# A change to a kernel

A Trainium2 kernel in raw Bass. Each change is traced through the code before it is run; then its result is given, and at the end why.

## The inputs

From the reference program:

~~~python
D_MODEL = 2048
BATCH = 1
SEQ = 256
DEPTH = 1
CHUNK = 64
PLE_DIM = 256
EPS = 1e-6
ATT_HEAD_DIM = 64
ATT_WIDTH = D_MODEL // 2
ATT_HEADS = ATT_WIDTH // ATT_HEAD_DIM
BAND_CHUNKS = 9
MAX_REL_DIST = 256
GLA_HEADS = 4
GLA_WIDTH = D_MODEL // 2
GLA_DV = GLA_WIDTH // GLA_HEADS
GLA_KEY_WIDTH = GLA_WIDTH // 2
GLA_DK = GLA_KEY_WIDTH // GLA_HEADS
GLA_GATE_RANK = 16
GLA_GATE_TAU = 16.0
MIX_WIDTH = ATT_WIDTH + GLA_WIDTH
IN_SPLITS = (ATT_WIDTH, ATT_WIDTH, ATT_WIDTH,
             GLA_KEY_WIDTH, GLA_KEY_WIDTH,
             GLA_WIDTH, GLA_WIDTH,
             GLA_GATE_RANK)
IN_PROJ_WIDTH = sum(IN_SPLITS)
D_FF = 5632
CONV_WIDTH = 3
HEAD_DIM = 64
A_Q_HEADS = 16
A_KV_HEADS = 4
A_GROUP = A_Q_HEADS // A_KV_HEADS
WINDOW = 128
B_HEADS = 16
BLOCK = 128
D_FF_2 = ((8 * D_MODEL // 3 + 255) // 256) * 256
A_Q_W = A_Q_HEADS * HEAD_DIM
A_KV_W = A_KV_HEADS * HEAD_DIM
B_W = B_HEADS * HEAD_DIM
IN_WIDTH = sum(IN_SPLITS_2)
_drawn_inputs = setup_inputs
def setup_inputs(seed=0):
    out = dict(first_inputs(seed))
    for name, value in second_inputs(seed + 1).items():
        if name != "x":
            out[name + "_2"] = value
    return out
def setup_inputs(seed=0):
    import zlib
    import numpy as np
    out = dict(_drawn_inputs(seed))
    spreads = {}
    factors = {'b_ffn_conv': 3.537,
     'norm_ple_w': 6.219,
     'norm_mix_g_2': 5.25,
     'sink_logits_2': 34.841,
     'norm_ffn_g_2': 4.071,
     'norm_final_g_2': 7.633}
    for name, (base, spread) in spreads.items():
        noise = np.random.default_rng([zlib.crc32(name.encode()), seed]).standard_normal(out[name].shape)
        drawn = base * np.exp(spread * noise) if base else spread * noise
        out[name] = __import__('jax').numpy.asarray(drawn.astype(out[name].dtype))
    for name, factor in factors.items():
        out[name] = (out[name] * factor).astype(out[name].dtype)
    return out
~~~

## The kernel

This version passes the check below. Parts that the changes do not touch are left out, as marked.

~~~python
from contextlib import ExitStack
import concourse.bass as bass
from concourse import mybir
F32 = mybir.dt.float32
F32R = mybir.dt.float32r
ACT = mybir.ActivationFunctionType
ALU = mybir.AluOpType
AXX = mybir.AxisListType.X
P = 128
T = 256
TB = T // P
D = 2048
KT = D // P
NT = 512
EPS = 1e-6
RING = 4
CHUNK_KT = 2
HD = 64
HEADS = 16
PAIRS = HEADS // 2
MAX_REL = 256
ATT_W = HEADS * HD
GLA_HEADS = 4
GLA_DK = 128
GLA_DV = 256
GLA_KW = GLA_HEADS * GLA_DK
GLA_W = GLA_HEADS * GLA_DV
RANK = 16
TAU = 16.0
LOOK = 64
QA1, KA1, VA1 = 0, ATT_W, 2 * ATT_W
QG1 = 3 * ATT_W
# ... lines 33 to 36 left out
FF = 5632
FKT = FF // P
# ... lines 39 to 42 left out
QB2, KB2, VB2 = 1536, 2560, 3584
GATES2 = 4608
C_IN1 = 0
C_OUT1 = C_IN1 + GATE1 // NT * 8
C_UP1 = C_OUT1 + D // NT * 8
C_DOWN1 = C_UP1 + 2 * FF // NT * 8
# ... lines 49 to 67 left out
G_X1 = 0
# ... lines 69 to 76 left out
N_IN1, N_F1, N_PLE, N_END1, N_IN2, N_F2, N_END2 = range(7)
# ... lines 78 to 80 left out
R_TILES = (10, 11)
GATE_SLOT, UP_SLOT, LOG_SLOT, DECAY_SLOT, GTURN_SLOT = 12, 15, 18, 24, 28
# ... lines 83 to 85 left out
W_TILE, S_TILE, IN2_TILES = 3, 9, 17
WINDOW_SLOTS = tuple(range(6, 38, 4))
STICK_TURN = 40
STICK_SLOTS = tuple(range(2, 34, 4))
TURN_IN, SECOND, WEIGHTS, WEIGH = -2, 1, 4, 6
def pair_at(starts, s):
    return starts.index(s) if s in starts else None
def banks(p):
    return 2 * (p % 2), 2 * (p % 2) + 1
# ... lines 95 to 102 left out
SCORES_FREE = 3 * P
SINK_FREE = SCORES_FREE + 4
NEG = -1e30
MASKED = -3e38
def pair(v, p):
    return v[p] if isinstance(v, tuple) else v
def two_blocks_kernel(nc, x, p, norm_mix_w, w_in, rel_bias, w_gate_up, b_gate, gla_norm_w, w_out, norm_ffn_w,
# ... lines 110 to 112 left out
    with ctx:
        def sem(name):
            return ctx.enter_context(nc.semaphore(name))
        place = [nc.sbuf_base + (-nc.sbuf_base) % 64]
        def sb(name, shape, dt=F32, at=None):
            size = 4
            for n in shape[1:]:
                size *= n
            size += -size % 64
            if at is None:
                at = place[0]
                place[0] += size
            else:
                ends.append(at + size)
            return nc.alloc_sbuf_tensor_at(name, shape, dt, offset=at)
# ... lines 128 to 136 left out
        A = sb("A", [P, KT, 2, T], F32R)
        AH, AL = A[:, :, 0, :], A[:, :, 1, :]
        WR = sb("WR", [P, RING, CHUNK_KT, NT])
        WH = sb("WH", [P, RING, CHUNK_KT, NT], F32R)
        WL = sb("WL", [P, RING, CHUNK_KT, NT], F32R)
        junk = sb("junk", [P, NT])
# ... lines 143 to 150 stand in the diff
        base = place[0] + (-place[0]) % 512
        assert stationary % 2048 == 0 and base % 512 == 0
        P1 = sb("P1", [P, TB, R_TILES[0] * NT], at=base)
        o1 = base + TB * R_TILES[0] * NT * 4
        late_a = base + QK_TILES[0] * NT * 4 + NT * 4
        late_b = late_a + R_TILES[0] * NT * 4
        LG = sb("LG", [P, TB, GLA_KW], at=late_a)
# ... lines 158 to 173 stand in the diff
        KI = sb("KI", [P, GLA_HEADS, T], at=o2 + 12288)
        ST = sb("ST", [P, 3, GLA_HEADS, GLA_DV], at=o2 + 16384)
        WGS = sb("WGS", [P, KT * 2 * RANK + P - 2 * RANK], F32R, at=o2 + 28672)
        wg_halves = WGS[:, 0:KT * 2 * RANK].rearrange("p (k h n) -> p k h n", h=2, n=RANK)
# ... lines 178 to 195 left out
        BL = sb("BL", [P, FKT, T], F32R, at=base + FKT * T * 4)
# ... lines 197 to 199 left out
        DG = sb("DG", [P, TB, P], at=o3 + 8192)
# ... lines 201 to 212 left out
        PQ = sb("PQ", [P, TB, GATES2], at=base)
# ... lines 214 to 225 left out
        rmax2 = sb("rmax2", [P, HEADS, 2], at=late_gates + 6656)
        sk = sb("sk", [P, HEADS], at=o4 + 32768)
        dist = sb("dist", [P, 2 * P], at=o4 + 32960)
        QK3 = sb("QK3", [P, PAIRS, 2, T], at=stationary + 16384)
# ... lines 230 to 236 stand in the diff
        ML = sb("ML", [P, KT, T], F32R, at=base + 16384)
        assert max(ends) <= nc.sbuf_usable_end, (max(ends), nc.sbuf_usable_end)
        acc = ctx.enter_context(nc.psum_tensor("acc", [P, 2, TB, NT], F32))
        tp = ctx.enter_context(nc.psum_tensor("tp", [P, 4, NT], F32))
        def acc_bank(n):
            return acc[:, n // 2, n % 2, :]
        w_loaded = [sem(f"w_loaded{s}") for s in range(RING)]
        hi_done, lo_done, chunk_used = sem("hi_done"), sem("lo_done"), sem("chunk_used")
        acc_free = [sem("acc_free0"), sem("acc_free1")]
        turned, turned_hi, turned_lo = sem("turned"), sem("turned_hi"), sem("turned_lo")
        x_in = [sem(f"x_in{n}") for n in range(KT // CHUNK_KT)]
        x_scaled, squared, sums, mean, root, inv_ready = (
            sem("x_scaled"), sem("squared"), sem("sums"), sem("mean"), sem("root"), sem("inv_ready"))
        norm_first, norms_in, convs_in, masks, mask_step = sem("norm_first"), sem("norms_in"), sem("convs_in"), sem("masks"), sem("mask_step")
        bias_in, bias_masked = sem("bias_in"), sem("bias_masked")
        qk_turned, qk_copied, qk_copied_v = sem("qk_turned"), sem("qk_copied"), sem("qk_copied_v")
# ... lines 253 to 257 left out
        gate_in, gate_pad, gate_hi, gate_lo, gate_pe, gate_v = (
            sem("gate_in"), sem("gate_pad"), sem("gate_hi"), sem("gate_lo"), sem("gate_pe"), sem("gate_v"))
        gla_in, logit_full, logit_step, softplus, la_done = (
            sem("gla_in"), sem("logit_full"), sem("logit_step"), sem("softplus"), sem("la_done"))
# ... lines 262 to 265 left out
        at_full, at_zero, at_copied, at_masked = sem("at_full"), sem("at_zero"), sem("at_copied"), sem("at_masked")
# ... lines 267 to 269 left out
        p_in, vec_turned, vec_ready = sem("p_in"), sem("vec_turned"), sem("vec_ready")
        u_low, u_ready, inv_spread, inv_row_full, inv_row_done = (
            sem("u_low"), sem("u_ready"), sem("inv_spread"), sem("inv_row_full"), sem("inv_row_done"))
        c_init, tap1, conv_done, gelu_done, h_ready, h_hi, h_lo = (
            sem("c_init"), sem("tap1"), sem("conv_done"), sem("gelu_done"),
            sem("h_ready"), sem("h_hi"), sem("h_lo"))
        hb_turned, hb_hi, hb_lo, g_mul = sem("hb_turned"), sem("hb_hi"), sem("hb_lo"), sem("g_mul")
        fw_in, sk_in, kd_done, sink_set = sem("fw_in"), sem("sk_in"), sem("kd_done"), sem("sink_set")
        o_full, o_hi, o_lo = sem("o_full"), sem("o_hi"), sem("o_lo")
        z_full, m_done, z_read, ez_done, ln_done, sp_done, arg_full, a_done, stick_pv = (
            sem("z_full"), sem("m_done"), sem("z_read"), sem("ez_done"), sem("ln_done"), sem("sp_done"),
            sem("arg_full"), sem("a_done"), sem("stick_pv"))
        def slices_of(count):
# ... lines 283 to 290 stand in the diff
        def evacuated(n):
            return acc_free[n % 2], A_IN1 + n // 2 + 1
# ... lines 293 to 298 stand in the diff
        def wide(v, shape):
            return v.to_broadcast(shape)
        def rows(w, kt, cols):
            return w[kt * P:(kt + CHUNK_KT) * P, cols].rearrange("(a p) n -> p a n", p=P)
# ... lines 303 to 305 left out
        def _(sp):
# ... lines 307 to 314 left out
            def load_narrow(w, kt, cols, base, j, it, per):
# ... lines 316 to 318 left out
                sp.dma_start(WR[:, n % RING].rearrange("p a (b n) -> p (a b) n", n=T),
                             w[kt * P:(kt + 4) * P, cols].rearrange("(a p) n -> p a n", p=P)
                             ).then_inc(w_loaded[n % RING], 16)
# ... lines 322 to 324 left out
            def plain(w, base, n0, n1):
                with sp.Fori(n0, n1) as n:
                    tile(w, n * NT, KT, base, 0, n, 8)
            sp.dma_start(norm_rows[0:KT, :], by_row(norm_mix_w)).then_inc(norm_first, 16)
            def load_x(n):
# ... lines 330 to 336 stand in the diff
                if n > 1:
                    load_x(n)
                load(w_in, CHUNK_KT * n, slice(QG1, QG1 + NT), C_IN1, n)
            def queries_and_keys(n, i):
                for q in range(KT // CHUNK_KT):
                    j = C_IN1 + 8 * n + q
                    sp.wait_ge(hi_done, j - RING + 1)
                    sp.wait_ge(lo_done, j - RING + 1)
# ... lines 345 to 387 left out
        def _(pool):
# ... lines 389 to 405 left out
            pool.wait_ge(x_in[2], 16)
# ... lines 407 to 412 left out
            pool.wait_ge(mask_step, 7)
            pool.memset(tri_le[0:LOOK, LOOK:P], 0.0).then_inc(masks, 1)
# ... lines 415 to 433 stand in the diff
                pool.tensor_tensor(U[:, n % 2], U[:, n % 2], wide(inv_row[:], [P, 2, T]), ALU.mult).then_inc(u_ready, 1)
            pool.wait_ge(h_lo, 1 + 2 * (FF // NT))
            pool.dma_start(pin[:], p.rearrange("(a p) n -> p a n", p=P)).then_inc(p_in, 16)
            pool.wait_ge(chunk_used, C_PROJ)
# ... lines 438 to 448 left out
            for tb in range(TB):
                for twin in range(2):
                    pool.tensor_copy(KD[:, tb, :, twin, :], PQ[:, tb, KA2:KA2 + KV_HEADS * HD]
                                     .rearrange("p (g d) -> p g d", d=HD)).then_inc(kd_done, 1)
# ... lines 453 to 455 left out
        def _(pe):
            def chunk(H, L, kt, base, j, a, first, last, it=None, per=0, into=acc):
                n = base + j
                if n:
                    pe.wait_ge(lo_done, (n if it is None else n + per * it) + 1)
# ... lines 461 to 466 stand in the diff
                        begin, end = first and k == 0, last and k == CHUNK_KT - 1
                        pe.matmul(o, H[:, kt + k, cols], WH[:, s, k], start=begin, stop=False)
                        pe.matmul(o, H[:, kt + k, cols], WL[:, s, k], start=False, stop=False)
                        mm = pe.matmul(o, L[:, kt + k, cols], WH[:, s, k], start=False, stop=end)
                mm.then_inc(chunk_used, 1)
            def tile(H, L, nk, base, j0, a, count, it=None, per=0, each=1, kt0=0, between=None, groups=None, into=acc):
# ... lines 473 to 479 stand in the diff
                        between(q)
            def turn(src, group, gs, ready=None, every=False):
                for g in gs:
                    n = group + g
                    if every:
                        pe.wait_ge(*ready(g))
                    elif ready is not None and g % 2 == 0:
                        pe.wait_ge(*ready(g // 2))
                    if n >= 4:
                        pe.wait_ge(turned_lo, n - 3)
                    for k in range(2):
                        for tb in range(TB):
                            mm = pe.transpose(tp[:, n % 4, k * T + tb * P:k * T + (tb + 1) * P],
                                              src(2 * g + k, tb), ident[:])
                    mm.then_inc(turned, 1)
            def x_cols(kt, tb):
                return X[:, tb, kt * P:(kt + 1) * P]
# ... lines 497 to 517 left out
            def half(h):
                return slice((h % 2) * HD, (h % 2 + 1) * HD)
            def scores(p, g, Q, K, k_at):
                for a, b, c in ((0, P, P), (P, T, T)):
                    for h in (2 * p, 2 * p + 1):
                        o = tp[:, banks(p)[h % 2], a:a + c]
                        mm = pe.matmul(o, Q[half(h), p, a:b], K[half(h), k_at(h), 0:c], start=True, stop=True)
                        if a:
                            mm.then_inc(s_full, 1)
            def turn_weights(p, g, B, extra=0):
                pe.wait_ge(p_scaled, 2 * g + 2)
                for h in range(2):
                    for b in range(3):
# ... lines 531 to 541 stand in the diff
                for n in range(count):
                    pe.matmul(acc_bank(2)[:, 0:P], neg_ones[:], neg_ones[:], start=True, stop=True)
            pe.wait_ge(ones_set, 1)
            keep_busy(3)
            pe.wait_ge(masks, 1)
            pe.wait_ge(norm_first, 16)
            pe.transpose(acc_bank(3)[:, 0:KT], norm_rows[0:KT, :], ident[0:KT, 0:KT]).then_inc(vec_turned, 1)
            def turn_convs(q):
# ... lines 550 to 556 left out
                for n in range(4):
                    mm = pe.transpose(acc_bank(2)[:, n * 2 * FKT:(n + 1) * 2 * FKT], conv_rows[:, n, :],
                                      ident[0:2 * FKT, 0:2 * FKT])
                mm.then_inc(vec_turned, 1)
            def x_landed(g):
                return x_in[g], 16
            def turn_next(q):
                turn_convs(q)
# ... lines 565 to 571 stand in the diff
                for b in range(4):
                    mm = pe.transpose(tp[:, bank, b * P:(b + 1) * P], block_of(b // TB, b % TB), ident[:])
                mm.then_inc(qk_turned, 1)
            def v_band(h, kb):
# ... lines 576 to 579 left out
            def gate_logits():
                pe.wait_ge(gate_lo, 1)
                for k in range(KT):
                    cols = slice(k * 2 * RANK, k * 2 * RANK + P)
                    mm = pe.matmul(tp[:, 0, :], WGS[:, cols], A[:, k].rearrange("p h t -> p (h t)"), start=(k == 0),
                                   stop=(k == KT - 1))
                mm.then_inc(gate_pe, 1)
            def gla_slot(s):
# ... lines 588 to 597 stand in the diff
                    pe.wait_ge(la_done, 1)
                    for tb in range(TB):
                        mm = pe.matmul(tp[:, tb, :], tri_gt[:], LA[:, tb, :], start=True, stop=True)
                    mm.then_inc(end_full, 1)
                elif s == DECAY_SLOT + 1:
                    for tb in range(TB):
                        for h in range(GLA_HEADS):
                            mm = pe.matmul(tp[:, 2 + h // 2, (h % 2) * T + tb * P:(h % 2) * T + (tb + 1) * P],
                                           LA[:, tb, h * P:(h + 1) * P], tri_le[:], start=True, stop=True)
                    mm.then_inc(cum_full, 1)
                elif GTURN_SLOT <= s < GTURN_SLOT + GLA_HEADS:
# ... lines 609 to 613 left out
                    for m, col in enumerate((QG_COL, KG_COL)):
                        for tb in range(TB):
                            mm = pe.transpose(tp[:, h, m * T + tb * P:m * T + (tb + 1) * P],
                                              P1[:, tb, col + h * P:col + (h + 1) * P], ident[:])
                    mm.then_inc(g_turned, 1)
                elif s in (STATE_SLOT, STATE_SLOT + 1):
# ... lines 620 to 623 left out
                    for h in range(2 * (s - STATE_SLOT), 2 * (s - STATE_SLOT) + 2):
                        for c in range(2):
                            rows_c = slice(c * LOOK, (c + 1) * LOOK)
                            mm = pe.matmul(tp[:, 2 * c + h // 2, (h % 2) * GLA_DV:(h % 2 + 1) * GLA_DV],
# ... lines 628 to 700 left out
            pe.wait_ge(o_lo, PAIRS)
            four_tiles(y1_cols, G_Y1 - 4, ZH, ZL, C_OUT1, A_OUT1, lambda n: (yg_done, n - 1), ahead=True,
                       after=turn_ahead(x_cols, G_F1, slices_of(A_OUT1), 2, 6))
            def narrow_tile(j0, a, count, it=None, between=None):
                pe.wait_ge(acc_free[a], count if it is None else count + 2 * it)
                for q in range(4):
                    n = C_UP1 + j0 + q
# ... lines 708 to 722 stand in the diff
            def both(kt):
                return A[:, kt].rearrange("p h t -> p (h t)")
            def last_groups(q):
                if q == 1:
                    turn(x_cols, G_F1, [6, 7], slices_of(A_OUT1))
                if q < 3:
                    pe.wait_ge(turned_lo, G_F1 + 2 * q + 4)
            def spread_inv(q):
                if q == 2:
                    pe.wait_ge(inv_spread, 1)
                    for tb in range(TB):
                        mm = pe.matmul(tp[:, 0, tb * P:(tb + 1) * P], neg_ones[:], DG[:, tb], start=True, stop=True)
# ... lines 735 to 775 left out
            def window_slot(s):
# ... lines 777 to 790 left out
                if p is not None:
                    pe.wait_ge(pt_copied, HEADS + 2 * p + 2)
                    weigh(p, PT2, v_window)
                q = s - STICK_TURN
                if q >= 0:
                    if q in (0, 2):
                        pe.wait_ge(o_lo, 2 * PAIRS - 1 + q // 2)
                    if q >= 4:
                        pe.wait_ge((qk_copied, qk_copied_v)[q % 2], PAIRS // 2 + 3 + (q - 4) // 2 + 1)
# ... lines 800 to 824 stand in the diff
                    arguments(p)
                p = pair_at(STICK_SLOTS, s)
                if p is not None:
                    pe.wait_ge((qk_copied, qk_copied_v)[p % 2], PAIRS // 2 + 3 + p // 2 + 1)
                    if p >= 2:
                        pe.wait_ge(o_lo, 2 * PAIRS + p - 1)
# ... lines 831 to 842 stand in the diff
            for n in range(S_TILE, IN2_TILES):
                tile(XH, XL, KT, C_IN2, 8 * n, n % 2, A_IN2 + n // 2,
                     between=lambda q: stick_slot(8 * (n - S_TILE) + q))
            pe.wait_ge(o_lo, 3 * PAIRS)
# ... lines 847 to 861 left out
            def turn_h(it, first):
                def go(q):
# ... lines 864 to 868 left out
                    for fb in range(4):
                        for tb in range(TB):
                            mm = pe.transpose(tp[:, fb // 2, (fb % 2) * T + tb * P:(fb % 2) * T + (tb + 1) * P],
# ... lines 872 to 908 left out
        def _(act):
            def hi(base, js, it=None, per=0):
                for j in js:
                    n = base + j
                    if n >= C_END:
                        continue
                    at = n if it is None else n + per * it
                    act.wait_ge(w_loaded[n % RING], 16 * landed(n) if it is None
                                else 16 * landed(n) + 16 * (per // RING) * it)
                    if it is not None or n >= RING:
                        act.wait_ge(chunk_used, at - RING + 1)
                    act.activation(WH[:, n % RING], WR[:, n % RING], ACT.Copy).then_inc(hi_done, 1)
            def turn(H, group, gs, w=None):
                for g in gs:
                    n = group + g
                    act.wait_ge(turned, n + 1)
                    if w is None:
                        last = act.activation(H[:, 2 * g:2 * g + 2, :].rearrange("p a t -> p (a t)"), tp[:, n % 4, :],
                                              ACT.Copy)
                    else:
                        for k in range(2):
                            last = act.activation(H[:, 2 * g + k, :], tp[:, n % 4, k * T:(k + 1) * T], ACT.Copy,
                                                  scale=gain(w, 2 * g + k))
                    last.then_inc(turned_hi, 1)
            def squares(ready, norm, slices=range(4)):
                for n in slices:
                    act.wait_ge(*ready(n))
                    if norm == 0 and n == 0:
                        act.wait_ge(sums_clear, 1)
                    if norm and n == 0:
                        act.wait_ge(sums, norm)
                    for tb in range(TB):
                        k = 8 * norm + 2 * n + tb
                        if k:
                            act.wait_ge(squared, k)
                        act.activation(junk[:], X[:, tb, n * NT:(n + 1) * NT], ACT.Square,
                                       accum_out=ss[:, tb, n:n + 1]).then_inc(squared, 1)
# ... lines 946 to 952 left out
            def start(base, H, group, w, ready, norm, done=0):
                for n in range(4):
                    hi_and_turn(base, 4 + n, H, group, [4 + n], w)
                    if n >= done:
                        squares(ready, norm, [n])
                if done:
                    hi(base, [8])
                sqrt_of(norm)
# ... lines 961 to 982 stand in the diff
                mid = P + extra
                act.wait_ge(s_neg, n + 1)
                if n >= 2:
# ... lines 986 to 990 left out
            def copy_weights(p, g, B):
                for h in range(2):
# ... lines 993 to 995 left out
                    act.activation(B[:, h, :], tp[:, banks(p)[h], 0:3 * P], ACT.Copy).then_inc(pt_copied, 1)
            def out_hi(H, kt, p, g):
                act.wait_ge(o_full, g + 1)
                act.activation(H[:, kt, :], tp[:, banks(p)[0], 0:T], ACT.Copy).then_inc(o_hi, 1)
            def copy_pair(Q, K, m, p, bank):
                if m % 2 == 0:
                    act.wait_ge(qk_turned, m + 1)
# ... lines 1003 to 1016 stand in the diff
                    act.wait_ge(logit_step, 4)
                    act.activation(LG[:], LG[:], ACT.Exp).then_inc(softplus, 1)
                elif s == LOG_SLOT + 1:
# ... lines 1020 to 1214 left out
            def gates(n):
                a = (S_TILE + n) % 2
                act.wait_ge(chunk_used, C_IN2 + 8 * (S_TILE + n + 1))
                if n == 4:
                    act.wait_ge(o_full, 2 * PAIRS)
                for tb in range(TB):
# ... lines 1221 to 1228 stand in the diff
                if p is not None:
                    for h in (2 * p, 2 * p + 1):
                        act.wait_ge(arg_full, h + 1)
                        act.wait_ge(o_full, 2 * PAIRS + p)
                        act.activation(SA[:, h % 2, :], tp[:, banks(p)[h % 2], 0:3 * P], ACT.Exp).then_inc(a_done, 1)
                for late in range(2):
                    p = pair_at(STICK_SLOTS, s - late)
                    if p is not None:
                        h = 2 * p + late
                        act.wait_ge(z_read, h + 1)
# ... lines 1239 to 1249 stand in the diff
            hi(C_BR, range(28, 32))
            hi_and_turn(C_BR, 32, MH, G_M2, range(4))
            hi_and_turn(C_OUT2, 4, MH, G_M2, range(4, 8))
            hi(C_OUT2, range(8, 30))
# ... lines 1254 to 1293 left out
        def _(dve):
            def lo(base, js, it=None, per=0):
                for j in js:
                    n = base + j
                    if n >= C_END:
                        continue
                    at = n if it is None else n + per * it
                    dve.wait_ge(hi_done, at + 1)
                    dve.tensor_tensor(WL[:, n % RING], WR[:, n % RING], WH[:, n % RING].bitcast(F32),
                                      ALU.subtract).then_inc(lo_done, 1)
            def turn(H, L, group, gs, w=None):
                for g in gs:
                    n = group + g
                    dve.wait_ge(turned_hi, n + 1)
                    if w is None:
                        last = dve.tensor_tensor(L[:, 2 * g:2 * g + 2, :].rearrange("p a t -> p (a t)"), tp[:, n % 4, :],
                                                 H[:, 2 * g:2 * g + 2, :].bitcast(F32).rearrange("p a t -> p (a t)"),
                                                 ALU.subtract)
                    else:
                        for k in range(2):
                            last = dve.scalar_tensor_tensor(
                                L[:, 2 * g + k, :], tp[:, n % 4, k * T:(k + 1) * T], gain(w, 2 * g + k),
                                H[:, 2 * g + k, :].bitcast(F32), ALU.mult, ALU.subtract)
                    last.then_inc(turned_lo, 1)
# ... lines 1318 to 1347 left out
            dve.memset(neg_ones[:], -1.0).then_inc(ones_set, 1)
            dve.memset(smean[:], 0.0).then_inc(acc_free[0], 1)
            dve.memset(ss[:], 0.0).then_inc(sums_clear, 1)
# ... lines 1351 to 1359 stand in the diff
                turn(AH, AL, G_X1, [n], 0)
                lo(C_IN1, [n])
            lo(C_IN1, [8])
            dve.wait_ge(vec_turned, 2)
            dve.tensor_copy(gnw[:], acc_bank(3)[:, 6 * KT:6 * KT + GLA_DV // P]).then_inc(gnw_in, 1)
            dve.tensor_copy(vec[:, KT:6 * KT], acc_bank(3)[:, KT:6 * KT]).then_inc(vec_ready, 1)
            dve.tensor_copy(vec[:, 6 * KT:], acc_bank(2)[:, 0:8 * FKT]).then_inc(acc_free[1], 1)
            dve.wait_ge(vec_ready, 2)
# ... lines 1368 to 1390 left out
            def state(c, h, bank):
# ... lines 1392 to 1395 left out
                else:
                    dve.scalar_tensor_tensor(ST[:, c, h, :], ST[:, c - 1, h, :], EB[:, h, (c + 1) * LOOK - 1:(c + 1) * LOOK],
                                             upd, ALU.mult, ALU.add).then_inc(state_done, 1)
            def gla_slot(s):
                if s == GATE_SLOT - 2:
                    dve.wait_ge(gate_hi, 1)
                    dve.tensor_tensor(WGL, WG[:], WGH.bitcast(F32), ALU.subtract).then_inc(gate_lo, 1)
                elif s == GATE_SLOT:
                    dve.wait_ge(gate_pe, 1)
# ... lines 1405 to 1412 stand in the diff
                                                 ALU.mult, ALU.add).then_inc(logit_step, 1)
                elif s == UP_SLOT + 1:
# ... lines 1415 to 1548 left out
            def up1(it, split):
                for half in range(2):
# ... lines 1551 to 1564 left out
                    dve.tensor_tensor(BL[:, rows_h, :], CV[:, 0], BH[:, rows_h, :].bitcast(F32),
                                      ALU.subtract).then_inc(h_lo, 1)
                    split([j + 7])
            with dve.Fori(0, FF // NT) as i:
                up1(i, lambda js: lo(C_UP1, js, i, 16))
            def last_down():
                lo(C_DOWN1, range(70, 81))
# ... lines 1572 to 1579 stand in the diff
                    for tb in range(TB):
                        last = dve.tensor_copy(PP[:, tb, n * NT:(n + 1) * NT], acc[:, 0, tb, :])
                    last.then_inc(acc_free[0], 1)
                lo(C_PROJ, [4 + n])
# ... lines 1584 to 1681 left out
            for s in range(8 * (IN2_TILES - S_TILE)):
# ... lines 1683 to 1686 left out
                lo(C_IN2, [8 * S_TILE + 4 + s])
                for late in range(2):
                    p = pair_at(STICK_SLOTS, s - 1 - late)
                    if p is not None:
# ... lines 1691 to 1696 stand in the diff
            lo(C_BR, range(4, 8))
            dve.wait_ge(acc_free[0], A_BR[0])
            dve.wait_ge(acc_free[1], A_BR[1])
            def merge(n, second, first=None):
                ga, gb = PG[:, :, bass.ds(n * NT, NT)], PG[:, :, bass.ds(n * NT + D, NT)]
                dve.wait_ge(chunk_used, 8 * n + (C_BR + 4))
                dve.tensor_tensor(ga, acc[:, 0] if first is None else first, ga, ALU.mult).then_inc(acc_free[0], 1)
# ... lines 1704 to 1795 left out
~~~

## The check

Each version is built for the chip and then run in the instruction-level simulator with its race detector on. The run must end, and the outputs must be finite and agree with the reference within bounds. A version can fail by a data race, a semaphore race, a deadlock, NaN or inf, wrong values, a read of memory that it has not written, or a refusal by the build. The simulator fills memory that was never written with NaN and refuses most reads of bytes that still belong to an earlier tile. The race detector takes semaphore waits and drains, with what follows from them, as order. Queue order serves between TensorE's matmuls and transposes, except in the row-tile case below; on another engine it does not order a compute instruction's write after an earlier compute instruction's read, whatever the distance. It also counts as data races, when nothing orders them, two engines on one PSUM bank and 32-partition quadrant, reads included; two matmuls from different row tiles of one tiling mode into one bank and quadrant; and two Pool instructions in which different Q7 cores both read or both write the same 16 partitions, the cores being counted from each operand's start partition. A wait on an engine's compute instruction covers its earlier compute instructions. Most reads of SBUF or PSUM bytes last written under another tensor's name are refused, padding included.

## Change 1, to the kernel above

~~~diff
--- before.py
+++ after.py
@@ -143,8 +143,7 @@
         ident = sb("ident", [P, P])
         neg_tri = sb("neg_tri", [P, P])
         neg_ones = sb("neg_ones", [P, P])
-        ident_r = sb("ident_r", [P, P], F32R)
-        mask_r = sb("mask_r", [P, P], F32R)
+        neg_mask = sb("neg_mask", [P, P])
         smean = sb("smean", [P, TB])
         sroot = sb("sroot", [P, TB])
         inv = sb("inv", [P, 7, TB])
@@ -158,16 +157,17 @@
         LM = sb("LM", [P, TB, GLA_KW], at=late_a + 4096)
         glT = sb("glT", [2 * RANK, T], at=late_a + 8192)
         LA = sb("LA", [P, TB, GLA_KW], at=late_b)
-        wgu = sb("wgu", [2 * RANK, GLA_KW], at=late_b + 4096)
+        wgu = sb("wgu", [3 * 2 * RANK, GLA_KW], at=late_b + 4096)
         bgb = sb("bgb", [P, GLA_KW], at=late_b + 6144)
         tri_le = sb("tri_le", [P, P], at=late_a + 9216)
         tri_gt = sb("tri_gt", [P, P], at=late_a + 9728)
-        neg_mask = sb("neg_mask", [P, P], at=late_b + 9216)
         WG = sb("WG", [P, KT, RANK], at=late_b + 8192)
+        wgu_r = sb("wgu_r", [3 * 2 * RANK, GLA_KW], F32R, at=o1)
         EN = sb("EN", [P, GLA_HEADS, T], at=o1)
         AT = sb("AT", [P, TB * GLA_HEADS, P], at=o1 + 4096)
         BIAS = sb("BIAS", [P, HEADS, 3 * P], at=o1 + 8192)
         o2 = o1 + 32768
+        gl_r = sb("gl_r", [3 * 2 * RANK, T], F32R, at=o2)
         EB = sb("EB", [P, GLA_HEADS, T], at=o2)
         KE = sb("KE", [P, TB, GLA_KW], at=o2 + 4096)
         QD = sb("QD", [P, GLA_HEADS, T], at=o2 + 8192)
@@ -230,7 +230,13 @@
         QT3, KT3 = QK3[:, :, 0, :], QK3[:, :, 1, :]
         SM = sb("SM", [P, 4, SCORES_FREE], at=base)
         SE = sb("SE", [P, 4, SCORES_FREE], at=base + GATES2 * 4)
+        SEL = sb("SEL", [P, 4, SCORES_FREE], F32R, at=base)
         SA = sb("SA", [P, 2, SCORES_FREE], at=base + 6144)
+        SEH = sb("SEH", [P, 4, SCORES_FREE], F32R, at=base + GATES2 * 4 + 6144)
+        ident_r = sb("ident_r", [P, P], F32R, at=base + 9216)
+        mask_r = sb("mask_r", [P, 2, P], F32R, at=base + 9728)
+        ones_r = sb("ones_r", [P, P], F32R, at=base + 10752)
+        tri_r = sb("tri_r", [P, P], F32R, at=base + 11264)
         XH = sb("XH", [P, KT, T], F32R, at=o4)
         XL = sb("XL", [P, KT, T], F32R, at=o4 + 16384)
         MH = sb("MH", [P, KT, T], F32R, at=base)
@@ -283,8 +289,9 @@
             return lambda n: (acc_free[n % 2], pair(count, n % 2) + n // 2 + 1)
         def slices_scaled(first):
             return lambda n: (x_scaled, first + n + 1)
-        masks_r = sem("masks_r")
-        gate_half = sem("gate_half")
+        masks_r, sp_high, sp_split = sem("masks_r"), sem("sp_high"), sem("sp_split")
+        gate_half, gl_hi, up_hi, up_lo = sem("gate_half"), sem("gl_hi"), sem("up_hi"), sem("up_lo")
+        gl_lo = sem("gl_lo")
         m_ready = sem("m_ready")
         weighted, scaled_act, scaled_dve = sem("weighted"), sem("scaled_act"), sem("scaled_dve")
         inv_both, gnw_in = sem("inv_both"), sem("gnw_in")
@@ -293,6 +300,7 @@
         fg_in, out_done, last_added = sem("fg_in"), sem("out_done"), sem("last_added")
         rows_done, late_square, sums_clear = sem("rows_done"), sem("late_square"), sem("sums_clear")
         first_in, first_hi, first_lo, ones_set = sem("first_in"), sem("first_hi"), sem("first_lo"), sem("ones_set")
+        first_turned, first_xhi, first_xlo = sem("first_turned"), sem("first_xhi"), sem("first_xlo")
         block = ctx.enter_context(nc.Block())
         def gain(w, kt):
             return gnw[:, kt % 2:kt % 2 + 1] if w is gnw else nw[:, w, kt:kt + 1]
@@ -330,7 +338,6 @@
                 cols = slice(n * T, (n + 1) * T)
                 sp.dma_start(X[:, :, cols], x[:, cols].rearrange("(a p) n -> p a n", p=P)).then_inc(x_in[n], 16)
             load_x(0)
-            sp.dma_start(WR[:, 0, 0], w_in[0:P, QG1:QG1 + NT]).then_inc(first_in, 16)
             load_x(1)
             sp.dma_start(WR[:, 0, 1], w_in[P:2 * P, QG1:QG1 + NT]).then_inc(w_loaded[0], 16)
             for n in range(1, KT // CHUNK_KT):
@@ -415,19 +422,23 @@
             pool.memset(tri_gt[LOOK:P, 0:LOOK], 0.0).then_inc(masks, 1)
             pool.wait_ge(chunk_used, 3)
             pool.dma_start(WG[:], w_in[:, GATE1:GATE1 + RANK].rearrange("(k p) n -> p k n", p=P)).then_inc(gate_in, 16)
-            for half in range(2):
-                pool.dma_start(wgu[half * RANK:(half + 1) * RANK, :], w_gate_up).then_inc(gla_in, 16)
+            for copy in range(6):
+                pool.dma_start(wgu[copy * RANK:(copy + 1) * RANK, :], w_gate_up).then_inc(gla_in, 16)
             pool.dma_start(bgb[:], b_gate.partition_broadcast(P)).then_inc(gla_in, 16)
-            pool.wait_ge(chunk_used, 20)
-            pool.dma_start(BIAS[:], bass.AP(tensor=rel_bias.tensor, offset=1,
-                                            ap=[[1, P], [2 * MAX_REL + 1, HEADS], [1, 3 * P]])).then_inc(bias_in, 16)
-            pool.wait_ge(bias_in, 16)
-            pool.memset(BIAS[0:LOOK, :, P:P + LOOK], MASKED).then_inc(bias_masked, 1)
-            pool.wait_ge(bias_masked, 1)
+            pool.wait_ge(masks, 5)
             pool.memset(AT[:], 0.0).then_inc(at_zero, 1)
+            for n in range(4):
+                pool.wait_ge(chunk_used, 20 + 5 * n)
+                heads = slice(4 * n, 4 * n + 4)
+                pool.dma_start(BIAS[:, heads, :], bass.AP(tensor=rel_bias.tensor, offset=1 + 4 * n * (2 * MAX_REL + 1),
+                                                          ap=[[1, P], [2 * MAX_REL + 1, 4], [1, 3 * P]])
+                               ).then_inc(bias_in, 16)
+            pool.wait_ge(at_zero, 1)
             pool.wait_ge(at_copied, 1)
             pool.affine_select(out=AT[:], in_=AT[:], compare_op=ALU.is_ge, fill=0.0, base=0,
                                pattern=[[0, TB * GLA_HEADS], [1, P]], channel_multiplier=-1).then_inc(at_masked, 1)
+            pool.wait_ge(bias_in, 64)
+            pool.memset(BIAS[0:LOOK, :, P:P + LOOK], MASKED).then_inc(bias_masked, 1)
             pool.wait_ge(inv_row_done, 1)
             for n in range(4 * (FF // NT)):
                 pool.wait_ge(acc_free[n % 2], A_UP1 + n // 2 + 1)
@@ -461,6 +472,7 @@
                 for k in range(CHUNK_KT):
                     if n == 0:
                         pe.wait_ge(*((first_lo, 1), (lo_done, 1))[k])
+                        pe.wait_ge(*((first_xlo, 1), (turned_lo, 1))[k])
                     for tb in range(TB):
                         cols = slice(tb * P, (tb + 1) * P)
                         o, s = into[:, a, tb, :] if into is acc else into[:, tb, :], n % RING
@@ -473,7 +485,7 @@
                 if into is acc:
                     pe.wait_ge(acc_free[a], count if it is None else count + each * it)
                 for q in range(nk // CHUNK_KT):
-                    if groups is not None:
+                    if groups is not None and base + j0 + q:
                         pe.wait_ge(turned_lo, groups + kt0 // 2 + q + 1)
                     chunk(H, L, kt0 + CHUNK_KT * q, base, j0 + q, a, q == 0, q == nk // CHUNK_KT - 1, it, per, into)
                     if between is not None:
@@ -531,11 +543,11 @@
                         col = b * P + (extra if b else 0)
                         mm = pe.transpose(tp[:, banks(p)[h], b * P:(b + 1) * P], B[:, h, col:col + P], ident[:])
                     mm.then_inc(pt_full, 1)
-            def weigh(p, B, v_of):
+            def weigh(p, B, v_of, at=(0, T)):
                 o = tp[:, banks(p)[0], :]
                 for kb in range(TB):
                     for h in range(2):
-                        mm = pe.matmul(o[half(h), kb * P:T], v_of(2 * p + h, kb), B[:, h, kb * T:kb * T + T - kb * P],
+                        mm = pe.matmul(o[half(h), kb * P:T], v_of(2 * p + h, kb), B[:, h, at[kb]:at[kb] + T - kb * P],
                                        start=(kb == 0), stop=(kb == 1), skip_group_check=True)
                 mm.then_inc(o_full, 1)
             def keep_busy(count):
@@ -565,7 +577,13 @@
                 if q < 6:
                     turn(x_cols, G_X1, [2 + q], x_landed, True)
             keep_busy(2)
-            turn(x_cols, G_X1, range(2), x_landed, True)
+            pe.wait_ge(x_in[0], 16)
+            for k in range(CHUNK_KT):
+                for tb in range(TB):
+                    mm = pe.transpose(tp[:, 2 * k, tb * P:(tb + 1) * P], x_cols(k, tb), ident[:])
+                mm.then_inc(turned if k else first_turned, 1)
+            keep_busy(3)
+            turn(x_cols, G_X1, [1], x_landed, True)
             keep_busy(1)
             tile(AH, AL, KT, C_IN1, 0, 0, A_IN1, groups=G_X1, between=turn_next)
             def turn_four(m, block_of, bank):
@@ -588,10 +606,11 @@
                 if s == GATE_SLOT:
                     gate_logits()
                 elif s == UP_SLOT:
-                    pe.wait_ge(gate_v, 1)
-                    pe.wait_ge(gla_in, 48)
+                    pe.wait_ge(gl_lo, 1)
+                    pe.wait_ge(gl_hi, 2)
+                    pe.wait_ge(up_lo, 1)
                     for tb in range(TB):
-                        mm = pe.matmul(tp[:, 2 + tb, :], glT[:, tb * P:(tb + 1) * P], wgu[:], start=True, stop=True)
+                        mm = pe.matmul(tp[:, 2 + tb, :], gl_r[:, tb * P:(tb + 1) * P], wgu_r[:], start=True, stop=True)
                     mm.then_inc(logit_full, 1)
                 elif s == DECAY_SLOT:
                     pe.wait_ge(masks, 5)
@@ -708,15 +727,24 @@
                     pe.wait_ge(lo_done, (n if it is None else n + 16 * it) + 1)
                     high = WH[:, n % RING].rearrange("p a (b n) -> p (a b) n", n=T)
                     low = WL[:, n % RING].rearrange("p a (b n) -> p (a b) n", n=T)
-                    for k in range(4):
-                        kt = 4 * q + k
-                        for f in range(2):
-                            o, cols = acc[:, a, f, :], slice(f * P, (f + 1) * P)
-                            if kt == 0:
-                                pe.matmul(o, high[:, k, cols], both(kt), start=True, stop=False)
-                            pe.matmul(o[:, 0:T], low[:, k, cols], AH[:, kt], start=False, stop=False)
-                            if kt:
-                                mm = pe.matmul(o, high[:, k, cols], both(kt), start=False, stop=(kt == KT - 1))
+                    places = [(k, f) for k in range(4) for f in range(2)]
+                    def remainders():
+                        for k, f in places:
+                            mm = pe.matmul(acc[:, a, f, 0:T], low[:, k, f * P:(f + 1) * P], AH[:, 4 * q + k], start=False,
+                                           stop=False)
+                        return mm
+                    def rounded():
+                        for k, f in places:
+                            kt = 4 * q + k
+                            mm = pe.matmul(acc[:, a, f, :], high[:, k, f * P:(f + 1) * P], both(kt), start=(kt == 0),
+                                           stop=(kt == KT - 1))
+                        return mm
+                    if q % 2 == 0:
+                        rounded()
+                        mm = remainders()
+                    else:
+                        remainders()
+                        mm = rounded()
                     mm.then_inc(chunk_used, 1)
                     if between is not None:
                         between(q)
@@ -800,25 +828,23 @@
                     turn_four(PAIRS + 6 + q,
                               lambda b, tb: PQ[:, tb, (QB2, KB2)[b] + q * P:(QB2, KB2)[b] + (q + 1) * P], q % 4)
             def logits(p):
-                for a, b, c in ((0, P, 0), (P, T, T)):
+                for a, b, c in ((0, P, P), (P, T, 0)):
                     for h in (2 * p, 2 * p + 1):
                         z = tp[:, banks(p)[h % 2], c:c + T - a]
                         pe.matmul(z, KT3[half(h), p, a:b], QT3[half(h), p, a:T], start=(a == 0), stop=False,
                                   skip_group_check=True)
                 for h in range(2):
-                    z = tp[:, banks(p)[h], :]
-                    pe.matmul(z[:, 0:3 * P].rearrange("p (b q) -> p b q", q=P)[:, 0:3:2, :], ident_r[:],
-                              wide(mask_r[:, None, :], [P, 2, P]), start=False, stop=True,
-                              skip_group_check=True).then_inc(z_full, 1)
+                    pe.matmul(tp[:, banks(p)[h], 0:T], ident_r[:], mask_r[:].rearrange("p b q -> p (b q)"), start=False,
+                              stop=True, skip_group_check=True).then_inc(z_full, 1)
             def arguments(p):
                 for h in (2 * p, 2 * p + 1):
-                    pe.wait_ge(sp_done, h + 1)
+                    pe.wait_ge(sp_split, h + 1)
                     z, i = tp[:, banks(p)[h % 2], :], h % 4
-                    pe.matmul(z[:, P:T], neg_ones[:], SE[:, i, T:3 * P], start=False, stop=False, skip_group_check=True)
-                    pe.matmul(z[:, T:3 * P], neg_tri[:], SE[:, i, T:3 * P], start=False, stop=False,
-                              skip_group_check=True)
-                    pe.matmul(z[:, 0:T], neg_tri[:], SE[:, i, 0:T], start=False, stop=True,
-                              skip_group_check=True).then_inc(arg_full, 1)
+                    for S in (SEH, SEL):
+                        pe.matmul(z[:, T:3 * P], ones_r[:], S[:, i, 0:P], start=False, stop=False, skip_group_check=True)
+                        mm = pe.matmul(z[:, 0:3 * P], tri_r[:], S[:, i, :], start=False, stop=(S is SEL),
+                                       skip_group_check=True)
+                    mm.then_inc(arg_full, 1)
             def stick_slot(s):
                 p = pair_at(STICK_SLOTS, s - WEIGHTS)
                 if p is not None:
@@ -831,12 +857,12 @@
                     elif p == 0:
                         pe.wait_ge(qk_copied, PAIRS // 2 + 7)
                         pe.wait_ge(qk_copied_v, PAIRS // 2 + 7)
-                        pe.wait_ge(masks_r, 1)
+                        pe.wait_ge(masks_r, 5)
                     logits(p)
                 p = pair_at(STICK_SLOTS, s - WEIGH)
                 if p is not None:
                     pe.wait_ge(a_done, 2 * p + 2)
-                    weigh(p, SA, lambda h, kb: PQ[:, kb, VB2 + h * HD:VB2 + (h + 1) * HD])
+                    weigh(p, SA, lambda h, kb: PQ[:, kb, VB2 + h * HD:VB2 + (h + 1) * HD], (P, 0))
             for n in range(W_TILE, S_TILE):
                 tile(XH, XL, KT, C_IN2, 8 * n, n % 2, A_IN2 + n // 2,
                      between=lambda q: window_slot(8 * (n - W_TILE) + q))
@@ -961,22 +987,27 @@
             def plain(base, n_it, per=16):
                 with act.Fori(0, n_it) as i:
                     hi(base, range(4, 4 + per), i, per)
+            act.dma_start(WR[:, 0, 0], w_in[0:P, QG1:QG1 + NT]).then_inc(first_in, 16)
             act.preload_act_table_set("sqrt_and_others")
+            act.wait_ge(vec_ready, 1)
+            act.wait_ge(first_turned, 1)
+            act.activation(AH[:, 0, :], tp[:, 0, 0:T], ACT.Copy, scale=gain(0, 0)).then_inc(first_xhi, 1)
             act.wait_ge(first_in, 16)
             act.activation(WH[:, 0, 0], WR[:, 0, 0], ACT.Copy).then_inc(first_hi, 1)
-            act.wait_ge(vec_ready, 1)
-            for n in range(4):
+            act.wait_ge(turned, 1)
+            act.activation(AH[:, 1, :], tp[:, 2, 0:T], ACT.Copy, scale=gain(0, 1)).then_inc(turned_hi, 1)
+            act.wait_ge(w_loaded[0], 16)
+            act.activation(WH[:, 0, 1], WR[:, 0, 1], ACT.Copy).then_inc(hi_done, 1)
+            def x_squares(n):
+                squares(lambda n: (turned, G_X1 + 2 * n + 2), N_IN1, [n])
+            for n in range(1, 8):
                 turn(AH, G_X1, [n], 0)
-                if n == 0:
-                    act.wait_ge(w_loaded[0], 16)
-                    act.activation(WH[:, 0, 1], WR[:, 0, 1], ACT.Copy).then_inc(hi_done, 1)
-                else:
-                    hi(C_IN1, [n])
-            for n in range(4):
-                turn(AH, G_X1, [4 + n], 0)
-                hi(C_IN1, [4 + n])
-                squares(lambda n: (turned, G_X1 + 2 * n + 2), N_IN1, [n])
-            hi(C_IN1, range(8, 10))
+                hi(C_IN1, [n])
+                if n in (2, 4, 6):
+                    x_squares(n // 2 - 1)
+            hi(C_IN1, [8])
+            x_squares(3)
+            hi(C_IN1, [9])
             sqrt_of(N_IN1)
             hi(C_IN1, range(10, 12))
             def exps(n, h, S, B, M, R, extra=0):
@@ -1003,14 +1034,16 @@
                     act.activation(Q[:, p, :], tp[:, bank, 0:T], ACT.Copy, scale=HD ** -0.5)
                     act.activation(K[:, p, :], tp[:, bank, T:2 * T], ACT.Copy).then_inc(qk_copied, 1)
             def gla_slot(s):
-                if s == GATE_SLOT - 3:
-                    act.wait_ge(masks, 5)
-                    act.activation(ident_r[:], ident[:], ACT.Copy)
-                    act.activation(mask_r[:], neg_mask[:], ACT.Copy).then_inc(masks_r, 1)
-                elif s == GATE_SLOT - 2:
+                if s == GATE_SLOT - 2:
                     act.wait_ge(gate_in, 16)
                     act.wait_ge(gate_pad, 1)
                     act.activation(WGH, WG[:], ACT.Copy).then_inc(gate_hi, 1)
+                elif s == GATE_SLOT:
+                    act.wait_ge(gla_in, 16 * 7)
+                    act.activation(wgu_r[:], wgu[:], ACT.Copy).then_inc(up_hi, 1)
+                    act.wait_ge(gate_v, 1)
+                    for copy in (0, 2):
+                        act.activation(gl_r[copy * 2 * RANK:(copy + 1) * 2 * RANK, :], glT[:], ACT.Copy).then_inc(gl_hi, 1)
                 elif s == LOG_SLOT - 1:
                     act.preload_act_table_set("natural_log_exp_and_others")
                 elif s == LOG_SLOT:
@@ -1221,8 +1254,14 @@
                     last = act.activation(PG[:, tb, n * NT:(n + 1) * NT], acc[:, a, tb, :], ACT.Sigmoid,
                                           scale=inv[:, N_IN2, tb:tb + 1])
                 last.then_inc(acc_free[a], 1)
-                if 8 * n < STICK_SLOTS[-1] + WEIGHTS:
+                if 8 * n + 9 < STICK_SLOTS[-1] + WEIGHTS:
                     act.preload_act_table_set("natural_log_exp_and_others")
+            act.wait_ge(qk_turned, 2 * PAIRS + 6)
+            act.activation(ident_r[:], ident[:], ACT.Copy).then_inc(masks_r, 1)
+            act.activation(ones_r[:], neg_ones[:], ACT.Copy).then_inc(masks_r, 1)
+            act.activation(tri_r[:], neg_tri[:], ACT.Copy).then_inc(masks_r, 1)
+            for n in range(2):
+                act.activation(mask_r[:, n, :], neg_mask[:], ACT.Copy).then_inc(masks_r, 1)
             for s in range(8 * (IN2_TILES - S_TILE)):
                 hi(C_IN2, [8 * S_TILE + 4 + s])
                 p = pair_at(STICK_SLOTS, s - WEIGHTS)
@@ -1239,11 +1278,17 @@
                         act.activation(SE[:, h % 4, :], SE[:, h % 4, :], ACT.Exp).then_inc(ez_done, 1)
                         act.wait_ge(ez_done, h + 1)
                         act.activation(SE[:, h % 4, :], SE[:, h % 4, :], ACT.Ln, bias=1.0).then_inc(ln_done, 1)
+                    p = pair_at(STICK_SLOTS, s - 2 - late)
+                    if p is not None:
+                        h = 2 * p + late
+                        act.wait_ge(sp_done, h + 1)
+                        act.activation(SEH[:, h % 4, :], SE[:, h % 4, :], ACT.Copy).then_inc(sp_high, 1)
                 p = pair_at(STICK_SLOTS, s - WEIGH)
                 if p is not None:
                     out_hi(AH, PAIRS + p, p, 2 * PAIRS + p)
-                if s % 8 == 7:
-                    gates(s // 8)
+                if s % 8 == 1 and s > 8:
+                    gates(s // 8 - 1)
+            gates(IN2_TILES - S_TILE - 1)
             hi(C_BR, range(4, 12))
             with act.Fori(1, D // NT - 1) as i:
                 hi(C_BR, range(4, 12), i, 8)
@@ -1351,9 +1396,14 @@
             dve.memset(WGS[:, KT * 2 * RANK:].bitcast(F32), 0.0).then_inc(gate_pad, 1)
             dve.wait_ge(vec_turned, 1)
             dve.tensor_copy(vec[:, 0:KT], acc_bank(3)[:, 0:KT]).then_inc(vec_ready, 1)
+            dve.wait_ge(first_xhi, 1)
+            dve.scalar_tensor_tensor(AL[:, 0, :], tp[:, 0, 0:T], gain(0, 0), AH[:, 0, :].bitcast(F32), ALU.mult,
+                                     ALU.subtract).then_inc(first_xlo, 1)
             dve.wait_ge(first_hi, 1)
             dve.tensor_tensor(WL[:, 0, 0], WR[:, 0, 0], WH[:, 0, 0].bitcast(F32), ALU.subtract).then_inc(first_lo, 1)
-            turn(AH, AL, G_X1, [0], 0)
+            dve.wait_ge(turned_hi, 1)
+            dve.scalar_tensor_tensor(AL[:, 1, :], tp[:, 2, 0:T], gain(0, 1), AH[:, 1, :].bitcast(F32), ALU.mult,
+                                     ALU.subtract).then_inc(turned_lo, 1)
             dve.wait_ge(hi_done, 1)
             dve.tensor_tensor(WL[:, 0, 1], WR[:, 0, 1], WH[:, 0, 1].bitcast(F32), ALU.subtract).then_inc(lo_done, 1)
             for n in range(1, 8):
@@ -1405,8 +1455,16 @@
                     dve.tensor_copy(glT[:], tp[0:2 * RANK, 0, 0:T]).then_inc(gate_half, 1)
                     dve.wait_ge(gate_half, 1)
                     dve.tensor_tensor(glT[:], tp[0:2 * RANK, 0, T:2 * T], glT[:], ALU.add).then_inc(gate_v, 1)
+                    w_low = slice(2 * 2 * RANK, 3 * 2 * RANK)
+                    dve.wait_ge(up_hi, 1)
+                    dve.tensor_tensor(wgu_r[w_low, :], wgu[w_low, :], wgu_r[w_low, :].bitcast(F32),
+                                      ALU.subtract).then_inc(up_lo, 1)
+                elif s == GATE_SLOT + 1:
+                    dve.wait_ge(gl_hi, 1)
+                    dve.tensor_tensor(gl_r[2 * RANK:2 * 2 * RANK, :], glT[:], gl_r[0:2 * RANK, :].bitcast(F32),
+                                      ALU.subtract).then_inc(gl_lo, 1)
                 elif s == UP_SLOT:
-                    dve.wait_ge(gla_in, 48)
+                    dve.wait_ge(gla_in, 16 * 7)
                     dve.wait_ge(logit_full, 1)
                     for tb in range(TB):
                         dve.scalar_tensor_tensor(LG[:, tb, :], tp[:, 2 + tb, :], inv[:, N_IN1, tb:tb + 1], bgb[:],
@@ -1572,8 +1630,9 @@
                 turn(PTH, PTL, G_P, [0])
                 lo(C_DOWN1, [81])
                 lo_and_turn(C_DOWN1, 82, AH, AL, G_PLE, range(4), 2)
-                lo(C_DOWN1, range(86, 92))
+                lo(C_DOWN1, range(86, 91))
             residuals(C_DOWN1, FKT // 2, last_down, first=8)
+            lo(C_DOWN1, [91])
             for n in range(D // NT):
                 if n % 2 == 0:
                     dve.wait_ge(chunk_used, C_PROJ + n + 1)
@@ -1691,6 +1750,13 @@
                         h = 2 * p + late
                         dve.wait_ge(ln_done, h + 1)
                         dve.tensor_tensor(SE[:, h % 4, :], SE[:, h % 4, :], SM[:, h % 4, :], ALU.add).then_inc(sp_done, 1)
+                for late in range(2):
+                    p = pair_at(STICK_SLOTS, s - 2 - late)
+                    if p is not None:
+                        h = 2 * p + late
+                        dve.wait_ge(sp_high, h + 1)
+                        dve.tensor_tensor(SEL[:, h % 4, :], SE[:, h % 4, :], SEH[:, h % 4, :].bitcast(F32),
+                                          ALU.subtract).then_inc(sp_split, 1)
                 p = pair_at(STICK_SLOTS, s - WEIGH)
                 if p is not None:
                     out_lo(AH, AL, PAIRS + p, p, 2 * PAIRS + p)
~~~

### Trace

1. Hunks, in order.
   - SBUF: `ident_r` and `mask_r` leave the persistent area and `neg_mask` enters it. `wgu` grows to 96 rows. New: `wgu_r` at `o1`, `gl_r` at `o2`, `SEL` on `SM`, and `SEH`, `ident_r`, `mask_r`, `ones_r`, `tri_r` inside `PQ`'s bytes.
   - Nine semaphores added.
   - SP loses the first weight DMA; ACT gains it.
   - Pool: six `wgu` copies, early `AT` memset, `BIAS` in four DMAs, its masking after the `AT` select.
   - PE: chunk 0 waits per k, the first transposes use banks 0 and 2, split logit matmul, regrouped `narrow_tile`, new stick layout, `weigh` offsets.
   - ACT: new opening, gate copies, constants before the stick loop, `sp_high`, later `gates`.
   - DVE: matching opening, `up_lo`, `gl_lo`, `sp_split`, `lo(C_DOWN1, [91])` moved.

2. Opening, PE. k=0 goes to `tp[:, 0]` with `first_turned`, k=1 to `tp[:, 2]` with `turned`=1, and group 1 goes to bank 1. Does group 2 (n=2, bank 2, no wait since n<4) overwrite k=1 before it is read? Group 2 is issued in `turn_next(0)`, after chunk 0, whose k=1 pass waits `turned_lo` 1. That increment comes from DVE's read of `tp[:, 2]`, after `turned_hi` 1 from ACT's read. Group 4 (bank 0) follows chunk 0's `first_xlo` wait. Both are ordered.

3. Opening, ACT and DVE.
   - ACT waits: `vec_ready` 1, `first_turned`, `first_in`, `turned` 1, `w_loaded[0]`.
   - DVE waits: `vec_turned`, then `first_xhi`, `first_hi`, `turned_hi` 1, `hi_done` 1. Each follows an earlier ACT step, so there is no cycle.
   - The gain read on DVE is ordered through ACT's `vec_ready` wait.
   - Chunk 0 skips `groups`, but its own waits cover AH/AL 0 and 1.
   - SP's refill of slot 0 needs `hi_done` 1 and `lo_done` 1, which cover the earlier `first_hi` and `first_lo`.

4. ACT loop n=1..7. Trip 1: `turned` 2, `hi([1])`. Trip 4: `turned` 5, which PE gives after chunk 2; `hi([4])` needs `chunk_used` 1; `x_squares(1)` needs `turned` 4, already met. Trip 7: `turned` 8 after chunk 5. Chunk q needs only `lo_done` q+1 and `turned_lo` q+1, given by trip q. It drains.

5. Pool. `masks` 5 precedes the `AT` memset, so the partition-64 memset is ordered against it. Four DMAs raise `bias_in` and the only printed wait is the full 64. The source offset 1+4n·513 selects heads 4n..4n+3. `gla_in` is 7·16=112, and both printed waits use it. Could `bias_masked` now come too late? It follows `at_copied` and `chunk_used` 35. The slots that wait for `bias_masked` and `at_masked` are left out. `late_a` overlays columns starting one tile past the start of the QK tiles, and `LG`/`LA` live there through slot 24, so those columns are filled after the gate work; that suggests, without proving, that attention follows. No printed line makes a cycle. What used `AT`'s bytes before slot 20 is also unseen.

6. Gate split. `gl_r` rows 0:32 high, 32:64 low, 64:96 high; `wgu_r` rows 0:64 high, 64:96 low. The product is hh + lh + hl, as intended.
   - DVE's inputs start in the same quadrant in each instruction.
   - ACT slot 12: `up_hi`, then `gate_v`. DVE slot 12 raises `gate_v`, then waits `up_hi`. No cycle, because ACT raises `up_hi` first.
   - PE waits `gl_lo` 1, `gl_hi` 2, `up_lo` 1; the last follows `up_hi`. All 96 rows of both operands are written under their own names.
   - `EN` and `EB` reuse these bytes with results derived from `cum_full`, which PE issues after the logits. `BIAS` ends at o1+8192+24576=`o2`, clear of `gl_r`.

7. `narrow_tile`. q=0: rounded first, kt=0 with `start` in banks f=0 and f=1, then remainders add. q=1: remainders, then rounded. q=3: rounded last with kt=15 stopping. No remainder precedes its start, and `mm` is the last matmul in each branch.

8. Stick layout. Logits: a=0 goes to columns 128:384 with start, a=128 to 0:128 onto bits just cleared, so it overwrites. The PSUM page of the Trainium skill states that `first_mm` clears the whole bank's bits on the 32-partition quadrants the matmul writes and a later matmul without it overwrites where they are clear. The mask over 0:256 covers (keys 1, queries 1) and (keys 0, queries 0): both diagonals. `ones_r` times S[0:128] goes into 256:384, which is keys 1 into keys 0 for queries 1: correct. `weigh` with (P, 0) reads 128:384 for kb=0 and 0:128 for kb=1: correct. The window's default (0, T) gives 0:256 and 256:384, as before.

9. Stick memory. `SA` ends at base+9216; the constants fill 9216..11776, which are tb 0 columns of QB2 and KB2. `SEH` fills 24576..30720, columns 1536..3071 of tb 1, below VB2 at 32768. Are those columns dead? ACT first waits `qk_turned` 2·8+6=22; the last turn is m=8+6+7=21, the 22nd increment. Yes. `masks_r` gets 1+1+1+2=5, and PE waits 5.

10. `SEL` over `SM`. Within h, DVE reads `SM` (`sp_done`), ACT writes `SEH` (`sp_high`), and only then does DVE write `SEL`. For h+4, new logits come at slot S+8, after `arguments` at S+4 on PE, so `z_full` h+5 covers PE's reads of `SEL` and `SEH`. The line writing `SM` is left out, but it derives from those logits.

11. Stick slots for a pair at S: `ln_done` S and S+1; `sp_done` S+1 and S+2; `sp_high` and `sp_split` S+2 and S+3; `arguments` S+4. Each cross-engine wait looks at the same or an earlier slot. ACT at S+2 waits only for DVE's S+1. No cycle.

12. `gates`: s=9,17,...,57 give n=0..6, and the call after the loop gives 7. Tile n+2 starts at chunk 8n+16; ACT's slot 8n+9 needs only chunk 8n+9. Preload: 8n+9<34 for n=0..3, so the table is back before the last Exp at slot 34.

13. `lo(C_DOWN1, [91])` stays before `C_PROJ+4`, so counting order holds. By `C_DOWN1`'s 22·4=88 chunks, the down tiles need only chunks through 87, so `residuals` does not depend on it.

14. Space: persistent use falls by 512 bytes per partition, and no overlay extends past its old neighbours.

15. Weighing. No printed fault was found. The riskiest new accesses are `SEH` and the constants in `PQ`, closed by `act.wait_ge(qk_turned, 2 * PAIRS + 6)`. The remaining doubt is the unseen slots that use `bias_masked` and `at_masked`, where a hang is possible. The forecast is that it passes.

Verdict before the run: it passes the check (chance of passing: 83 in 100).

### Result

The version passed the check. It also gave the right result on a Trainium2 chip.

## Why change 1 passed

A near version failed with a data race:

~~~text
RaceCondition: Serialization hazard (Pool instruction with Q7 core 0 writing SBUF partitions 64-79 then Pool instruction with Q7 core 4 writing SBUF partitions 64-79): the earlier instruction is Pool instruction #27 and engine Pool is only synchronized with Pool instructions through #15 when the current instruction issues; two Q7 cores both reading, or both writing, the same 16 SBUF partitions at the same time can corrupt data and hang the Pool engine (seen on trn2 hardware). Make the Pool engine wait for the earlier instruction's completion before it issues the current one.
Earlier instruction:
[cut]
~~~

From that version to this one:

~~~diff
--- before.py
+++ after.py
@@ -426,4 +426,5 @@
                 pool.dma_start(wgu[copy * RANK:(copy + 1) * RANK, :], w_gate_up).then_inc(gla_in, 16)
             pool.dma_start(bgb[:], b_gate.partition_broadcast(P)).then_inc(gla_in, 16)
+            pool.wait_ge(masks, 5)
             pool.memset(AT[:], 0.0).then_inc(at_zero, 1)
             for n in range(4):
~~~

The riskiest place is Pool's `pool.memset(AT[:], 0.0)`, moved up to follow the mask memsets. By the check's rule, which counts the cores from each operand's start partition, `pool.memset(tri_gt[LOOK:P, 0:LOOK], 0.0)` starts at partition 64, so core 0 writes 64-79. `AT[:]` starts at 0, so core 4 writes 64-79. The deciding rule is the message's: Pool must wait for the earlier instruction's completion. The GPSIMD page agrees that queue order does not hold Q7 cores apart.

`pool.wait_ge(masks, 5)` supplies that wait, since the `tri_gt` memset carries `.then_inc(masks, 1)`. The near version lacks exactly this line, and its message shows Pool synchronized only through #15 when the earlier instruction was #27. The message's naming is cut; among the printed Pool writes, `tri_gt` then `AT` is the pair that fits its cores and the added wait. `pool.wait_ge(chunk_used, 3)` does not help: the printed PE code before chunk 2 waits only `masks` 1.

In the kernel before the change, `pool.wait_ge(bias_masked, 1)` stood before the `AT` memset. That later Pool memset's completion covered `tri_gt`. The `BIAS[0:LOOK]` memset starts at 0 and writes partitions 0-63, so it did not meet `tri_gt`'s rows.

The trace in hindsight. The forecast was right. Step 5 decided it: "`masks` 5 precedes the `AT` memset", though without naming the Q7 cores.

False steps:
- Step 3, "Each follows an earlier ACT step": `vec_turned` is raised by PE.
- Step 4, "Chunk q needs only `lo_done` q+1 and `turned_lo` q+1": chunk 0 also waits `first_lo` and `first_xlo`.
- Step 5, "`LG`/`LA` live there through slot 24": PE still reads `LA` in slot `DECAY_SLOT + 1`, which is 25.
- Step 11, "ACT at S+2 waits only for DVE's S+1": `hi` there also waits `w_loaded` and `chunk_used`.
- Step 12, "needs only chunk 8n+9": slot 9 also waits `sp_done` 4, for h=3.

Steps 5 and 10 rested on left-out lines: the `bias_masked` and `at_masked` waits, earlier use of `AT`'s bytes, and the `SM` write. The pass settles those doubts for this version.

To carry over. When a Pool memset is moved or a wait before it removed, compare its start partition with earlier Pool writes: if different Q7 cores reach the same 16 partitions, find the Pool wait that covers the earlier one.
